# A change to a kernel

A Trainium2 kernel in Tile. Each change is traced through the code before it is run; then its result is given, and at the end why.

## The inputs

From the reference program:

~~~python
D_MODEL = 1024
BATCH = 1
SEQ = 512
DEPTH = 1
GRID_W = 64
D_A = D_MODEL
A_BLOCKS = 16
A_BW = D_A // A_BLOCKS
CONV_W = 4
RG_C = 8.0
N_HEADS = 16
HEAD_DIM = 64
D_B = N_HEADS * HEAD_DIM
WIN_R = 8
WIN_C = 16
IN_SPLITS = (D_A, D_A, D_B, D_B, D_B, D_B, D_MODEL, D_MODEL)
IN_COLS = sum(IN_SPLITS)
EPS = 1e-6
kernel_name = "hybrid_rglru_natten_gated_encoder"
_drawn_inputs = setup_inputs
def setup_inputs(seed: int = 0) -> dict:
    key = jax.random.key(seed)
    ks = jax.random.split(key, 26)
    n = lambda k, shp, s: jax.random.normal(k, shp, jnp.float32) * s
    def lam_init(k):
        a0 = jax.random.uniform(k, (DEPTH, D_A), jnp.float32, 0.9, 0.999)
        u = a0 ** (1.0 / RG_C)
        return jnp.log(u) - jnp.log1p(-u)
    return {
        "x": n(ks[0], (BATCH, SEQ, D_MODEL), 1.0),
        "c": n(ks[1], (BATCH, D_MODEL), 1.0),
        "g_pre": 1.0 + n(ks[2], (DEPTH, D_MODEL), 0.02),
        "w_c": n(ks[3], (DEPTH, D_MODEL, 3 * D_MODEL), D_MODEL ** -0.5),
        "b_c": n(ks[4], (DEPTH, 3 * D_MODEL), 0.02),
        "w_in": n(ks[5], (DEPTH, D_MODEL, IN_COLS), D_MODEL ** -0.5),
        "conv_w": n(ks[6], (DEPTH, CONV_W, D_A), CONV_W ** -0.5),
        "conv_b": n(ks[7], (DEPTH, D_A), 0.02),
        "w_r_f": n(ks[8], (DEPTH, A_BLOCKS, A_BW, A_BW), A_BW ** -0.5),
        "b_r_f": n(ks[9], (DEPTH, D_A), 0.02),
        "w_i_f": n(ks[10], (DEPTH, A_BLOCKS, A_BW, A_BW), A_BW ** -0.5),
        "b_i_f": n(ks[11], (DEPTH, D_A), 0.02),
        "lam_f": lam_init(ks[12]),
        "w_r_b": n(ks[13], (DEPTH, A_BLOCKS, A_BW, A_BW), A_BW ** -0.5),
        "b_r_b": n(ks[14], (DEPTH, D_A), 0.02),
        "w_i_b": n(ks[15], (DEPTH, A_BLOCKS, A_BW, A_BW), A_BW ** -0.5),
        "b_i_b": n(ks[16], (DEPTH, D_A), 0.02),
        "lam_b": lam_init(ks[17]),
        "rpb": n(ks[18], (DEPTH, N_HEADS, 2 * WIN_R - 1, 2 * WIN_C - 1), 0.1),
        "w_pa": n(ks[19], (DEPTH, D_A, D_MODEL), D_A ** -0.5),
        "w_pb": n(ks[20], (DEPTH, D_B, D_MODEL), D_B ** -0.5),
        "w_o": n(ks[21], (DEPTH, D_MODEL, D_MODEL), D_MODEL ** -0.5),
        "g_final": 1.0 + n(ks[22], (D_MODEL,), 0.02),
    }
def setup_inputs(seed=0):
    import zlib
    import numpy as np
    out = dict(_drawn_inputs(seed))
    spreads = {}
    factors = {'g_pre': 3.217,
     'b_r_f': 41.145,
     'b_i_f': 30.907,
     'b_r_b': 44.594,
     'b_i_b': 30.159,
     'rpb': 8.0,
     'g_final': 7.741}
    for name, (base, spread) in spreads.items():
        noise = np.random.default_rng([zlib.crc32(name.encode()), seed]).standard_normal(out[name].shape)
        drawn = base * np.exp(spread * noise) if base else spread * noise
        out[name] = __import__('jax').numpy.asarray(drawn.astype(out[name].dtype))
    for name, factor in factors.items():
        out[name] = (out[name] * factor).astype(out[name].dtype)
    return out
~~~

## The kernel

This version passes the check below.

~~~python
import heapq
import concourse.bass as bass
import concourse.tile as tile
from concourse import mybir
from concourse.masks import make_identity
from concourse._compat import with_exitstack
F32 = mybir.dt.float32
F32R = mybir.dt.float32r
AF = mybir.ActivationFunctionType
ALU = mybir.AluOpType
P = 128
S = 512
D = 1024
KD = D // P
NT = S // P
GW = 64
ROWS = S // GW
NH = 16
RPB_C = 31
RPB_N = 15 * RPB_C
PAD = 16
RPB_L = NH * RPB_N + 2 * PAD
EPS = 1e-6
BIG = 1e30
BLOCKS = [(0, 24, 8), (8, 32, 0), (24, 32, 0), (40, 24, 0)]
class Clock:
    def __init__(self):
        self.now = 0.0
        self.n = 0
        self.heap = []
    def spawn(self, gen, delay=0.0):
        self.n += 1
        heapq.heappush(self.heap, (self.now + delay, self.n, gen))
    def run(self):
        while self.heap and self.heap[0][0] <= self.now:
            _, _, gen = heapq.heappop(self.heap)
            d = next(gen, None)
            if d is not None:
                self.spawn(gen, d)
    def drain(self):
        while self.heap:
            self.now = max(self.now, self.heap[0][0])
            self.run()
@with_exitstack
def layer(ctx, tc, x, par, w_c, bc_gate, w_in, w_blk, rpb, amask, w_pa, w_pb, w_o, g_final, out):
    nc = tc.nc
    cp = ctx.enter_context(tc.tile_pool(name="cp", bufs=1))
    s2 = ctx.enter_context(tc.tile_pool(name="s2", bufs=76))
    wp = ctx.enter_context(tc.tile_pool(name="wp", bufs=3))
    tp = ctx.enter_context(tc.tile_pool(name="tp", bufs=4))
    ps = ctx.enter_context(tc.tile_pool(name="ps", bufs=1, space=bass.MemoryType.PSUM))
    dp = ctx.enter_context(tc.tile_pool(name="dp", bufs=1, space=bass.MemoryType.DRAM))
    ck = Clock()
    cnt = [0]
    def nm(s):
        cnt[0] += 1
        return f"{s}_{cnt[0]}"
    def T2(dt=F32):
        return s2.tile([P, S], dt, tag="s2", name=nm("s2"))
    def bank(tag, bufs):
        return ps.tile([P, 512], F32, tag=tag, name=nm(tag), bufs=bufs)
    def acc():
        return bank("acc", 3)
    def col(name):
        return tp.tile([P, 1], F32, tag=name, name=nm(name), bufs=6)
    def split_lo(eng, lo, src, hi):
        eng.tensor_tensor(lo, src, hi.bitcast(F32), op=ALU.subtract)
    def mm(o, a, b, first, last):
        nc.tensor.matmul(o, a, b, start=first, stop=last)
        n = 1
        for d in b.shape[1:]:
            n *= d
        ck.now += max(n, 256) / 2400.0 + 0.003
    def mm3(o, lh, ll, rh, rl, first, last):
        mm(o, lh, rh, first, False)
        mm(o, lh, rl, False, False)
        mm(o, ll, rh, False, last)
    ident = cp.tile([P, P], F32, name="ident")
    make_identity(nc, ident)
    onesc = cp.tile([P, P], F32, name="onesc")
    nc.gpsimd.memset(onesc, 1.0)
    prm = cp.tile([P, 120], F32, name="prm")
    silc = cp.tile([P, KD], F32, name="silc")
    msk = cp.tile([P, 80], F32, name="msk")
    par_sb = cp.tile([120, P], F32, name="par_sb")
    nc.sync.dma_start(par_sb, par)
    wc4 = w_c[:, 0:2 * D].rearrange("(k p) (s c) -> p k s c", p=P, s=2)
    wc_t, wv_t = {}, {}
    def wc_load(k, q):
        t = wp.tile([P, 4, 2, P], F32, tag="wraw", name=nm("wc"), bufs=5)
        for s in range(2):
            nc.sync.dma_start(t[:, :, s, :], wc4[:, 4 * q:4 * q + 4, s, k * P:(k + 1) * P])
        wc_t[k, q] = t
    def wv_load(k):
        t = wp.tile([P, D], F32, tag=("whi", "wlo")[k % 2], name=nm("wv"), bufs=3)
        nc.sync.dma_start(t, w_in[k * P:(k + 1) * P, 4 * D:5 * D])
        wv_t[k] = t
    xt = []
    for t in range(NT):
        a = wp.tile([P, D], F32, tag=("whi", "wlo")[t % 2], name=nm("xt"), bufs=3)
        nc.sync.dma_start(a, x[t * P:(t + 1) * P, :])
        xt.append(a)
        if t >= 2:
            wc_load(0, t - 2)
    wv_load(0)
    for q in range(2):
        wc_load(1, q)
    wv_load(1)
    pp = bank("pt", 2)
    nc.tensor.transpose(pp[:, :120], par_sb, ident[:120, :120])
    nc.vector.tensor_copy(prm, pp[:, :120])
    nc.scalar.activation(silc, prm[:, 0:8], AF.Sigmoid)
    nc.vector.tensor_tensor(silc, silc, prm[:, 0:8], op=ALU.mult)
    def rstd_of(ssq):
        var = col("var")
        nc.vector.tensor_scalar(var, ssq, 1.0 / D, EPS, op0=ALU.mult, op1=ALU.add)
        sd = col("sd")
        nc.scalar.activation(sd, var, AF.Sqrt)
        r = col("r")
        nc.vector.reciprocal(r, sd)
        q = col("q")
        nc.vector.tensor_tensor(q, r, r, op=ALU.mult)
        nc.vector.scalar_tensor_tensor(q, q, -0.5, var, op0=ALU.mult, op1=ALU.mult)
        r2 = col("r2")
        nc.vector.scalar_tensor_tensor(r2, q, 1.5, r, op0=ALU.add, op1=ALU.mult)
        return r2
    def norm(t):
        ssq = (col("ssq"), col("ssq"))
        junk = (T2(), T2())
        nc.scalar.activation(junk[0], xt[t][:, :512], AF.Square, accum_out=ssq[0])
        nc.vector.tensor_tensor_reduce(out=junk[1], in0=xt[t][:, 512:], in1=xt[t][:, 512:], scale=1.0, scalar=0.0,
                                       op0=ALU.mult, op1=ALU.add, accum_out=ssq[1])
        nc.vector.tensor_tensor(ssq[0], ssq[0], ssq[1], op=ALU.add)
        r = rstd_of(ssq[0])
        nc.vector.tensor_scalar(xt[t], xt[t], r, None, op0=ALU.mult)
    gaccs = {}
    def gemv_ops(k):
        g = [tp.tile([P, 2 * P], F32, tag="gacc", name=nm("gacc"), bufs=6) for _ in range(2)]
        gaccs[k] = g[0]
        for q in range(2):
            for kk in range(4):
                src = wc_t[k, q][:, kk, :, :].rearrange("p s c -> p (s c)")
                sc = silc[:, 4 * q + kk:4 * q + kk + 1]
                t = g[kk % 2]
                if q == 0 and kk < 2:
                    nc.vector.tensor_scalar(t, src, sc, None, op0=ALU.mult)
                else:
                    nc.vector.scalar_tensor_tensor(t, src, sc, t, op0=ALU.mult, op1=ALU.add)
                yield
        nc.vector.tensor_tensor(g[0], g[0], g[1], op=ALU.add)
        yield
    def take(gen, n):
        for _ in range(n):
            next(gen, None)
    gv = [gemv_ops(k) for k in range(KD)]
    for t in range(3):
        norm(t)
    take(gv[0], 4)
    norm(3)
    take(gv[0], 9)
    gp = bank("pt", 2)
    scs, shs = {}, {}
    def gemv_pe(k):
        for s in range(2):
            nc.tensor.matmul(gp[:, 2 * k + s:2 * k + s + 1], gaccs[k][:, s * P:(s + 1) * P], onesc[:, 0:1],
                             start=True, stop=True)
    def modulate(k):
        sc = col("sc")
        nc.vector.tensor_scalar(sc, gp[:, 2 * k + 1:2 * k + 2], prm[:, 24 + k:25 + k], 1.0, op0=ALU.add, op1=ALU.add)
        sh = col("sh")
        nc.vector.tensor_tensor(sh, gp[:, 2 * k:2 * k + 1], prm[:, 16 + k:17 + k], op=ALU.add)
        nc.vector.tensor_tensor(sc, sc, prm[:, 8 + k:9 + k], op=ALU.mult)
        scs[k], shs[k] = sc, sh
    hh, hl = {}, {}
    vh, vl = {}, {}
    xT = {}
    def v_split(k):
        for n in range(2):
            src = wv_t[k][:, n * 512:(n + 1) * 512]
            vh[k, n], vl[k, n] = T2(F32R), T2(F32R)
            nc.scalar.copy(vh[k, n], src)
            split_lo(nc.gpsimd, vl[k, n], src, vh[k, n])
    def h_hi(k):
        nc.scalar.activation(xT[k], xT[k], AF.Identity, bias=shs[k], scale=scs[k])
        hh[k] = T2(F32R)
        nc.scalar.copy(hh[k], xT[k])
    def h_lo(k):
        hl[k] = T2(F32R)
        split_lo(nc.vector, hl[k], xT[k], hh[k])
    def x_transpose(k):
        xp = bank(("s", "acc")[k % 2], (2, 3)[k % 2])
        for t in range(NT):
            nc.tensor.transpose(xp[:, t * P:(t + 1) * P], xt[t][:, k * P:(k + 1) * P], ident)
        xT[k] = T2()
        nc.scalar.copy(xT[k], xp)
    x_transpose(0)
    gemv_pe(0)
    modulate(0)
    h_hi(0)
    h_lo(0)
    v_split(0)
    for k in range(1, KD):
        x_transpose(k)
    VU = [(0, t) for t in range(NT)] + [(1, t) for t in range(NT)]
    NV = 7
    vps = {}
    for u, tag, bufs in zip(VU, ("acc", "acc", "acc", "s", "s", "pv", "pt"), (3, 3, 3, 2, 2, 1, 2)):
        vps[u] = bank(tag, bufs)
    def vmm(u, k):
        n, t = u
        ts = slice(t * P, (t + 1) * P)
        mm3(vps[u], hh[k][:, ts], hl[k][:, ts], vh[k, n], vl[k, n], k == 0, k == KD - 1)
    vscr = dp.tile([2, S, D], F32, name="vscr")
    def vout(u):
        n, t = u
        hi = T2(F32R)
        lo = T2(F32R)
        nc.scalar.copy(hi, vps[u])
        split_lo(nc.vector, lo, vps[u], hi)
        for s, a in ((0, hi), (1, lo)):
            nc.sync.dma_start(vscr[s, t * P:(t + 1) * P, n * 512:(n + 1) * 512], a.bitcast(F32))
    jobs = []
    for i in range(KD):
        jobs += [(w_in, 2 * D + i * P, nc.gpsimd), (w_in, 3 * D + i * P, nc.gpsimd)]
    for i in range(0, KD, 2):
        jobs += [(w_in, c * D + j * P, (nc.vector if c == 5 else nc.gpsimd)) for c in (0, 1, 5) for j in (i, i + 1)]
    for i in range(KD):
        jobs += [(w_in, 7 * D + i * P, nc.gpsimd), (w_pb, i * P, nc.vector),
                 (w_in, 6 * D + i * P, nc.gpsimd), (w_pa, i * P, nc.vector)]
    loaded, split, done = [], [], [0]
    def wahead(nl, ns):
        while len(loaded) < min(len(jobs), nl):
            w, c0, eng = jobs[len(loaded)]
            raw = wp.tile([P, KD, P], F32, tag="wraw", name=nm("wraw"), bufs=5)
            nc.sync.dma_start(raw, w[:, c0:c0 + P].rearrange("(k p) c -> p k c", p=P))
            loaded.append(raw)
        while len(split) < min(len(jobs), ns):
            raw, eng = loaded[len(split)], jobs[len(split)][2]
            hi = wp.tile([P, KD, P], F32R, tag="whi", name=nm("whi"), bufs=3)
            nc.scalar.copy(hi, raw)
            lo = wp.tile([P, KD, P], F32R, tag="wlo", name=nm("wlo"), bufs=3)
            split_lo(eng, lo, raw, hi)
            split.append((hi, lo))
    def proj(w, c0, rh, rl):
        n = done[0]
        assert jobs[n][0] is w and jobs[n][1] == c0
        done[0] += 1
        wahead(n + 4, n + 2)
        hi, lo = split[n]
        o = acc()
        for k in range(KD):
            mm3(o, hi[:, k, :], lo[:, k, :], rh[k], rl[k], k == 0, k == KD - 1)
            ck.run()
        return o
    H = (slice(0, 64), slice(64, 128))
    tok = lambda t: t.rearrange("p (r b c) -> p b r c", b=4, c=16)
    def bias_of(pr):
        raw = T2().rearrange("p (h f) -> p h f", h=2)
        base = RPB_L - 1 - (PAD + 2 * pr * RPB_N + RPB_C * (ROWS - 1) + 7 + 255)
        for h in range(2):
            src = bass.AP(rpb.tensor, rpb.offset + base - h * RPB_N, [[RPB_C, ROWS], [1, 16], [1, 256]])
            nc.sync.dma_start(raw[:, h, :], src)
        return raw
    def bias_ops(raw, res):
        part = list(raw.ap)[0]
        for v0, w, m0 in ((0, 32, 0), (8, 24, 32), (0, 24, 56)):
            nb = T2().rearrange("p (h f) -> p h f", h=2)
            res.append(nb)
            mv = msk[:, m0:m0 + w].unsqueeze(1).to_broadcast([P, ROWS, w])
            for h in range(2):
                view = bass.AP(raw.tensor, raw.offset + h * 256 + 255 - v0, [part, [-RPB_C, ROWS], [-1, w]])
                nc.gpsimd.tensor_tensor(nb[:, h, :ROWS * w].rearrange("p (r c) -> p r c", c=w), mv, view, op=ALU.subtract)
                yield
    nbs = {}
    take(gv[1], 3)
    for k in range(KD):
        if k + 2 < KD:
            for q in range(2):
                wc_load(k + 2, q)
            wv_load(k + 2)
        elif k == KD - 2:
            nc.sync.dma_start(msk, amask)
            raw0 = bias_of(0)
            wahead(2, 0)
        else:
            nbs[0] = []
            take(bias_ops(raw0, nbs[0]), 6)
            wahead(3, 1)
        for m, u in enumerate(VU[:NV]):
            vmm(u, k)
            if m == 0 and k + 1 < KD:
                v_split(k + 1)
            if m == 2 and k + 1 < KD:
                take(gv[k + 1], 9)
                gemv_pe(k + 1)
                modulate(k + 1)
                h_hi(k + 1)
                if k + 2 < KD:
                    take(gv[k + 2], 3)
                h_lo(k + 1)
    vt = {}
    def load_v(n):
        for b, (kc0, w, _) in enumerate(BLOCKS):
            for j in range(2):
                for s in range(2):
                    a = T2(F32R)
                    src = vscr[s].rearrange("(r c) d -> r c d", c=GW)[4 * j:4 * j + 4, kc0:kc0 + w, n * 512:(n + 1) * 512]
                    nc.sync.dma_start(a[:4 * w, :].bitcast(F32), src)
                    vt[n, b, j, s] = a
    for u in VU[:NV]:
        vout(u)
    u = VU[NV]
    vps[u] = bank("pt", 2)
    for k in range(KD):
        vmm(u, k)
        if k == 2:
            wahead(4, 2)
            load_v(0)
    ck.spawn(iter([vout(u)]))
    yatt = []
    hhl, hll = [hh[k] for k in range(KD)], [hl[k] for k in range(KD)]
    hhq, hlq = [tok(t) for t in hhl], [tok(t) for t in hll]
    def q_post(o, qa):
        for h in range(2):
            nc.scalar.activation(qa[h][H[h], :], o[H[h], :], AF.Copy, scale=-0.125)
        for h in range(2):
            nc.vector.scalar_tensor_tensor(qa[h][H[1 - h], :], o[H[h], :], -0.125, qa[h][H[h], :].bitcast(F32),
                                           op0=ALU.mult, op1=ALU.subtract)
        yield
    def k_post(o, ka, kb):
        for h in range(2):
            nc.scalar.copy(ka[h][H[h], :], o[H[h], :])
            nc.sync.dma_start(ka[h][H[1 - h], :].bitcast(F32), ka[h][H[h], :].bitcast(F32))
        for h in range(2):
            split_lo(nc.vector, kb[h][H[h], :], o[H[h], :], ka[h][H[h], :])
            nc.sync.dma_start(kb[h][H[1 - h], :].bitcast(F32), kb[h][H[h], :].bitcast(F32))
        yield
    def block(pr, b, qa, ka, kb, nbt, yt):
        n, off = pr // 4, (pr % 4) * P
        kc0, w, _ = BLOCKS[b]
        nk = ROWS * w
        sp = ps.tile([P, 2, 256], F32, tag="s", name=nm("sp"), bufs=2)
        nb = nbt[(1, 0, 0, 2)[b]]
        pe = T2().rearrange("p (h f) -> p h f", h=2)
        mn = [col("mn") for _ in range(2)]
        sm = [col("sum") for _ in range(2)]
        for h in range(2):
            qv = qa[h][:, b * P:(b + 1) * P]
            for i, kt in enumerate((ka, kb)):
                kv = kt[h].rearrange("p (r c) -> p r c", c=GW)[:, :, kc0:kc0 + w]
                mm(sp[:, h, :nk], qv, kv, i == 0, i == 1)
        for h in range(2):
            nc.vector.tensor_tensor_reduce(out=pe[:, h, :nk], in0=sp[:, h, :nk], in1=nb[:, h, :nk], scale=1.0,
                                           scalar=3e38, op0=ALU.add, op1=ALU.min, accum_out=mn[h])
        yield 0.8
        for h in range(2):
            nc.scalar.activation(pe[:, h, :nk], pe[:, h, :nk], AF.Exp, bias=mn[h], scale=-1.0, accum_out=sm[h])
        yield 1.3
        for h in range(2):
            rc = col("rc")
            nc.vector.reciprocal(rc, sm[h])
            nc.vector.tensor_scalar(pe[:, h, :nk], pe[:, h, :nk], rc, None, op0=ALU.mult)
        yield 1.5
        pt = ps.tile([P, 2, 2, P], F32, tag="pt", name=nm("ptp"), bufs=2)
        for h in range(2):
            for j in range(2):
                nc.tensor.transpose(pt[:4 * w, j, h, :], pe[:, h, j * 4 * w:(j + 1) * 4 * w], ident)
                ck.now += 0.109
        yield 0.4
        ph, pl = (T2(F32R).rearrange("p (j h q) -> p j h q", j=2, h=2) for _ in range(2))
        nc.scalar.copy(ph[:4 * w], pt[:4 * w])
        split_lo(nc.vector, pl[:4 * w], pt[:4 * w], ph[:4 * w])
        yield 2.0
        pv = ps.tile([P, 2, P], F32, tag="pv", name=nm("pvp"), bufs=1)
        for j in range(2):
            a = [vt[n, b, j, s][:4 * w, off:off + P] for s in range(2)]
            mm3(pv, a[0], a[1], ph[:4 * w, j], pl[:4 * w, j], j == 0, j == 1)
        yield 0.9
        for h in range(2):
            dst = yt[H[h], :].rearrange("p (r c) -> p r c", c=GW)[:, :, 16 * b:16 * b + 16]
            nc.vector.tensor_copy(dst, pv[H[h], h, :].rearrange("p (r c) -> p r c", c=16))
    def next_bias(pr):
        raw = bias_of(pr)
        yield 3.0
        nbs[pr] = []
        for _ in bias_ops(raw, nbs[pr]):
            yield 0.6
    lam = prm[:, 104:120]
    lt = [cp.tile([P, 16], F32, name=f"lt{i}") for i in range(5)]
    ab, ee, ss, s_2, pol = lt
    nc.vector.scalar_tensor_tensor(ab, lam, -1.0, lam, op0=ALU.mult, op1=ALU.max)
    nc.scalar.activation(ee, ab, AF.Exp, scale=-1.0)
    nc.vector.tensor_scalar(ss, ee, 2.0, None, op0=ALU.add)
    nc.vector.reciprocal(ss, ss)
    nc.vector.tensor_tensor(ss, ss, ee, op=ALU.mult)
    nc.vector.tensor_tensor(s_2, ss, ss, op=ALU.mult)
    nc.vector.tensor_scalar(pol, s_2, 1.0 / 19, 1.0 / 17, op0=ALU.mult, op1=ALU.add)
    for m in (15, 13, 11, 9, 7, 5, 3, 1):
        nc.vector.tensor_tensor(pol, pol, s_2, op=ALU.mult)
        nc.vector.tensor_scalar(pol, pol, 1.0 / m, None, op0=ALU.add)
    nc.vector.tensor_tensor(pol, pol, ss, op=ALU.mult)
    nc.vector.tensor_scalar(ab, lam, -1.0, 0.0, op0=ALU.mult, op1=ALU.max)
    sp8 = cp.tile([P, 16], F32, name="sp8")
    nc.vector.scalar_tensor_tensor(sp8, pol, 2.0, ab, op0=ALU.mult, op1=ALU.add)
    nc.vector.tensor_scalar(sp8, sp8, 8.0, None, op0=ALU.mult)
    sp8n = cp.tile([P, 16], F32, name="sp8n")
    nc.vector.tensor_scalar(sp8n, sp8, -1.0, None, op0=ALU.mult)
    for pr in range(8):
        qa, ka, kb = ((T2(F32R), T2(F32R)) for _ in range(3))
        if pr:
            ck.spawn(next_bias(pr), 6.0)
        if pr == 4:
            load_v(1)
        ck.spawn(q_post(proj(w_in, 2 * D + pr * P, hhq, hlq), qa), 0.1)
        ck.spawn(k_post(proj(w_in, 3 * D + pr * P, hhl, hll), ka, kb), 0.1)
        if pr == 0:
            nbt = nbs[0]
        else:
            nbt = nbs[pr]
        yt = T2()
        yatt.append(yt)
        for b in range(4):
            ck.spawn(block(pr, b, qa, ka, kb, nbt, yt), 5.0 + 4.0 * b)
    gw = {}
    def load_gates(q):
        raws = []
        for g in range(4):
            raw = T2().rearrange("p (t c) -> p t c", t=4)
            nc.gpsimd.memset(raw, 0.0)
            for e in range(2):
                src = w_blk[g, 8 * q:8 * q + 8].rearrange("(t e) i j -> e i t j", e=2)[e]
                nc.sync.dma_start(raw[e * 64:(e + 1) * 64, :, e * 64:(e + 1) * 64], src)
            raws.append(raw)
            yield 1.0
        for g in range(4):
            hi, lo = T2(F32R), T2(F32R)
            rf = raws[g].rearrange("p t c -> p (t c)")
            nc.scalar.copy(hi, rf)
            split_lo(nc.gpsimd, lo, rf, hi)
            for t in range(4):
                gw[g, 4 * q + t] = (hi[:, t * P:(t + 1) * P], lo[:, t * P:(t + 1) * P])
            yield 1.0
    yah, yal, ybh, ybl = {}, {}, {}, {}
    st = {}
    def xa_post(i, o, wait):
        xc = T2()
        nc.scalar.activation(xc, o, AF.Identity, bias=prm[:, 64 + i:65 + i], scale=prm[:, 48 + i:49 + i])
        for j, dd in ((0, -2), (1, -1), (3, 1)):
            wcol = prm[:, 32 + 8 * j + i:33 + 8 * j + i]
            a, b = (xc[:, -dd:], o[:, :dd]) if dd < 0 else (xc[:, :-dd], o[:, dd:])
            nc.vector.scalar_tensor_tensor(a, b, wcol, a, op0=ALU.mult, op1=ALU.add)
        yield 2.6
        xh, xl = T2(F32R), T2(F32R)
        nc.scalar.copy(xh, xc)
        split_lo(nc.vector, xl, xc, xh)
        yield wait
        ri = []
        for g in range(4):
            gp = bank(("s", "pt")[g % 2], 2)
            wh, wl = gw[g, i]
            mm3(gp, wh, wl, xh, xl, True, True)
            yield 0.1
            a = T2()
            nc.scalar.activation(a, gp, AF.Sigmoid, bias=prm[:, 72 + 8 * g + i:73 + 8 * g + i])
            ri.append(a)
        st[i, "ri"] = ri
        yield 2.0
        for g in (1, 3):
            nc.gpsimd.tensor_tensor(ri[g], ri[g], xc, op=ALU.mult)
    def silu(z, res, key):
        t = T2()
        nc.scalar.activation(t, z, AF.Sigmoid)
        nc.vector.tensor_tensor(t, z, t, op=ALU.mult)
        res[key] = t
        yield
    def zb_post(i, z):
        t = T2()
        nc.scalar.activation(t, z, AF.Sigmoid)
        nc.vector.tensor_tensor(t, z, t, op=ALU.mult)
        nc.vector.tensor_tensor(t, t, yatt[i], op=ALU.mult)
        yield 1.6
        ybh[i], ybl[i] = T2(F32R), T2(F32R)
        nc.scalar.copy(ybh[i], t)
        split_lo(nc.vector, ybl[i], t, ybh[i])
    def recur(tiles):
        dec = {}
        for i in tiles:
            for d in range(2):
                r, ig = st[i, "ri"][2 * d:2 * d + 2]
                c = 8 * d + i
                a, a2 = T2(), T2()
                nc.scalar.activation(a, r, AF.Exp, scale=sp8n[:, c:c + 1])
                nc.scalar.activation(r, r, AF.Tanh, scale=sp8[:, c:c + 1])
                yield 1.1
                nc.vector.tensor_tensor(a2, a, a, op=ALU.mult)
                nc.vector.scalar_tensor_tensor(r, a2, 1.0, r, op0=ALU.add, op1=ALU.mult)
                dec[i, d] = (a, a2, r, ig)
        yield 1.0
        for i in tiles:
            hs = []
            for d in range(2):
                a, u, gq, ig = dec[i, d]
                nc.scalar.activation(gq, gq, AF.Sqrt)
                yield 0.6
                nc.vector.tensor_tensor(u, gq, ig, op=ALU.mult)
                f = (lambda t: t) if d == 0 else (lambda t: t[:, ::-1])
                nc.vector.tensor_tensor_scan(f(ig), f(a), f(u), initial=0.0, op0=ALU.mult, op1=ALU.add)
                hs.append(ig)
            nc.gpsimd.tensor_tensor(hs[0], hs[0], hs[1], op=ALU.add)
            st[i, "h"] = hs[0]
        for i in tiles:
            yield 1.8
            y = st[i, "z"]
            nc.vector.tensor_tensor(y, y, st[i, "h"], op=ALU.mult)
            yah[i], yal[i] = T2(F32R), T2(F32R)
            nc.scalar.copy(yah[i], y)
            split_lo(nc.vector, yal[i], y, yah[i])
        for i in tiles:
            del st[i, "ri"], st[i, "h"], st[i, "z"]
    for g in range(4):
        tiles = (2 * g, 2 * g + 1)
        if g % 2 == 0:
            ck.spawn(load_gates(g // 2), 0.0)
        for m, i in enumerate(tiles):
            ck.spawn(xa_post(i, proj(w_in, i * P, hhl, hll), 5.5 - 2.0 * m), 0.1)
        for i in tiles:
            ck.spawn(silu(proj(w_in, D + i * P, hhl, hll), st, (i, "z")), 0.1)
        for i in tiles:
            ck.spawn(zb_post(i, proj(w_in, 5 * D + i * P, hhl, hll)), 0.1)
        ck.spawn(recur(tiles), 0.2)
    gate, gfin = [], []
    def gate_row():
        g = (T2(), T2())
        for kk in range(KD):
            for n in range(2):
                wr = T2()
                nc.sync.dma_start(wr, w_c[kk * P:(kk + 1) * P, 2 * D + n * 512:2 * D + (n + 1) * 512])
                yield 2.0
                if kk == 0:
                    nc.vector.tensor_scalar(g[n], wr, silc[:, 0:1], None, op0=ALU.mult)
                else:
                    nc.vector.scalar_tensor_tensor(g[n], wr, silc[:, kk:kk + 1], g[n], op0=ALU.mult, op1=ALU.add)
        for n in range(2):
            o = bank("pt", 2)
            yield 1.0
            nc.tensor.matmul(o, onesc, g[n], start=True, stop=True)
            ck.now += 0.86
            bcg = T2()
            nc.sync.dma_start(bcg, bc_gate[n * 512:(n + 1) * 512].partition_broadcast(P))
            nc.vector.tensor_tensor(bcg, o, bcg, op=ALU.add)
            gate.append(bcg)
            gf = T2()
            nc.sync.dma_start(gf, g_final[n * 512:(n + 1) * 512].partition_broadcast(P))
            gfin.append(gf)
    mh, ml = {}, {}
    woh, wol = {}, {}
    def sig_post(o, t):
        nc.scalar.activation(t, o, AF.Sigmoid)
        yield
    def mul_post(o, t):
        nc.vector.tensor_tensor(t, t, o, op=ALU.mult)
        yield
    def merge_post(i, o, t, t0):
        nc.vector.tensor_tensor(t, t, o, op=ALU.mult)
        nc.vector.tensor_tensor(t, t, t0, op=ALU.add)
        yield 1.3
        mh[i], ml[i] = T2(F32R), T2(F32R)
        nc.scalar.copy(mh[i], t)
        split_lo(nc.vector, ml[i], t, mh[i])
    def load_wo():
        for n in range(2):
            for k in range(KD):
                raw = wp.tile([P, 512], F32, tag="wraw", name=nm("wo"), bufs=5)
                nc.sync.dma_start(raw, w_o[k * P:(k + 1) * P, n * 512:(n + 1) * 512])
                yield 2.2
                woh[k, n], wol[k, n] = T2(F32R), T2(F32R)
                nc.scalar.copy(woh[k, n], raw)
                split_lo(nc.vector, wol[k, n], raw, woh[k, n])
    order = [range(KD)]
    for i in range(KD):
        if i == 0:
            ck.spawn(gate_row(), 8.0)
        if i == KD - 1:
            ck.spawn(load_wo(), 10.0)
        ts = []
        for w, gc, rh, rl in ((w_pb, 7 * D, ybh, ybl), (w_pa, 6 * D, yah, yal)):
            t = T2()
            ts.append(t)
            ck.spawn(sig_post(proj(w_in, gc + i * P, hhl, hll), t), 0.1)
            o = proj(w, i * P, rh, rl)
            if len(ts) == 1:
                ck.spawn(mul_post(o, t), 0.1)
            else:
                ck.spawn(merge_post(i, o, t, ts[0]), 0.1)
    yo, sq = {}, {}
    def epi(t, c0, w, o, last):
        n = c0 // 512
        gs = slice(c0 - n * 512, c0 - n * 512 + w)
        ts = slice(t * P, (t + 1) * P)
        xres, y = T2()[:, :w], T2()[:, :w]
        nc.sync.dma_start(xres, x[ts, c0:c0 + w])
        yield 0.1
        nc.vector.tensor_tensor(y, o, gate[n][:, gs], op=ALU.mult)
        nc.vector.tensor_tensor(y, y, xres, op=ALU.add)
        ssq = col("ssqo")
        nc.scalar.activation(xres, y, AF.Square, accum_out=ssq)
        if t in sq:
            nc.vector.tensor_tensor(ssq, ssq, sq[t], op=ALU.add)
        sq[t] = ssq
        yo.setdefault(t, []).append((c0, w, y))
        if not last:
            nc.vector.tensor_tensor(y, y, gfin[n][:, gs], op=ALU.mult)
            return
        r = rstd_of(ssq)
        for m, (c, wd, y) in enumerate(reversed(yo[t])):
            if m == 0:
                nc.vector.scalar_tensor_tensor(y, y, r, gfin[n][:, gs], op0=ALU.mult, op1=ALU.mult)
            elif m == 1:
                nc.scalar.activation(y, y, AF.Copy, scale=r)
            else:
                nc.vector.tensor_scalar(y, y, r, None, op0=ALU.mult)
            nc.sync.dma_start(out[ts, c:c + wd], y)
    pos = [acc(), acc(), acc(), bank("pv", 1)]
    for k in range(KD):
        while (k, 0) not in woh or k not in mh:
            ck.now += 0.2
            ck.run()
        for t in range(NT):
            ts = slice(t * P, (t + 1) * P)
            mm3(pos[t], mh[k][:, ts], ml[k][:, ts], woh[k, 0], wol[k, 0], k == 0, k == KD - 1)
            ck.run()
    for t in range(NT):
        ck.spawn(epi(t, 0, 512, pos[t], False), 0.7 * t)
    for t in range(NT):
        ts = slice(t * P, (t + 1) * P)
        for h in range(1 + (t == NT - 1)):
            w = 256 if t == NT - 1 else 512
            cs = slice(h * 256, h * 256 + w)
            o = bank(("s", "pt")[t % 2], 2)
            for k in range(KD):
                while (k, 1) not in woh:
                    ck.now += 0.2
                    ck.run()
                mm3(o[:, :w], mh[k][:, ts], ml[k][:, ts], woh[k, 1][:, cs], wol[k, 1][:, cs], k == 0, k == KD - 1)
                ck.run()
            ck.spawn(epi(t, 512 + h * 256, w, o[:, :w], t < NT - 1 or h == 1), 0.0)
    ck.drain()
    prev = {}
    for ins in nc.cur_bb.bb.instructions:
        if ins.engine in prev:
            tc.add_manual_dep(ins, prev[ins.engine].name,
                              mybir.DependencyInfo(mybir.DependencyClass.NoSync, mybir.DependencyReason.DATA),
                              reason="order")
        prev[ins.engine] = ins
_OUT_SHAPE = (1, S, D)
def _mask():
    import numpy as np
    i = np.arange(16)[:, None]
    v = np.arange(32)[None, :]
    inner = (v - i >= 0) & (v - i <= 15)
    kc = np.arange(24)[None, :]
    lo = np.maximum(i - 8, 0)
    left = (kc >= lo) & (kc <= lo + 15)
    hi = np.minimum(i, 8)
    right = (kc >= hi) & (kc <= hi + 15)
    ok = np.concatenate([inner, left, right], axis=1)
    return np.tile(np.where(ok, 0.0, BIG).astype(np.float32), (ROWS, 1))
def kernel(**inputs):
    import numpy as np
    import concourse.bacc as _bacc
    from concourse.bass_utils import run_bass_kernel_spmd as _run
    a = {k: np.ascontiguousarray(v) for k, v in inputs.items()}
    f = lambda n: a[n].reshape(-1)
    par = np.concatenate([
        f("c"), f("g_pre"), f("b_c")[:2 * D], f("conv_w"), f("conv_b"),
        f("b_r_f"), f("b_i_f"), f("b_r_b"), f("b_i_b"), f("lam_f"), f("lam_b"),
    ]).reshape(120, P)
    pad = np.zeros((1, PAD), np.float32)
    arrays = {
        "x": a["x"].reshape(S, D),
        "par": par,
        "w_c": a["w_c"].reshape(D, 3 * D),
        "bc_gate": f("b_c")[2 * D:].copy(),
        "w_in": a["w_in"].reshape(D, 8 * D),
        "w_blk": np.stack([a[n].reshape(16, 64, 64) for n in ("w_r_f", "w_i_f", "w_r_b", "w_i_b")]),
        "rpb": np.concatenate([pad, f("rpb")[None, ::-1], pad], axis=1),
        "amask": _mask(),
        "w_pa": a["w_pa"].reshape(D, D),
        "w_pb": a["w_pb"].reshape(D, D),
        "w_o": a["w_o"].reshape(D, D),
        "g_final": f("g_final"),
    }
    nc = _bacc.Bacc("TRN2", target_bir_lowering=False, num_devices=1)
    feed, args = {}, []
    for n, v in arrays.items():
        v = np.ascontiguousarray(v)
        feed[f"in_{n}_dram"] = v
        args.append(nc.dram_tensor(f"in_{n}_dram", v.shape, mybir.dt.from_np(v.dtype), kind="ExternalInput").ap())
    args.append(nc.dram_tensor("out_0_dram", (S, D), F32, kind="ExternalOutput").ap())
    with tile.TileContext(nc) as tc:
        layer(tc, *args)
    r = _run(nc, [feed], core_ids=[0])
    return r.results[0]["out_0_dram"].reshape(_OUT_SHAPE)
~~~

## The check

Each version is built for the chip and then run in the instruction-level simulator with its race detector on. The run must end, and the outputs must be finite and agree with the reference within bounds. A version can fail by a data race, a semaphore race, a deadlock, NaN or inf, wrong values, a read of memory that it has not written, or a refusal by the build. The simulator fills memory that was never written with NaN and refuses most reads of bytes that still belong to an earlier tile. Tile gives a tile its slot at its first write; tiles of one tag take their slots in the order in which the code first writes them, while other ready work may be reordered; a deadlock over slots is found when the kernel is built.

## Change 1, to the kernel above

~~~diff
--- before.py
+++ after.py
@@ -79,6 +79,8 @@
     make_identity(nc, ident)
     onesc = cp.tile([P, P], F32, name="onesc")
     nc.gpsimd.memset(onesc, 1.0)
+    epsc = cp.tile([P, 1], F32, name="epsc")
+    nc.gpsimd.memset(epsc, EPS)
     prm = cp.tile([P, 120], F32, name="prm")
     silc = cp.tile([P, KD], F32, name="silc")
     msk = cp.tile([P, 80], F32, name="msk")
@@ -111,28 +113,23 @@
     nc.vector.tensor_copy(prm, pp[:, :120])
     nc.scalar.activation(silc, prm[:, 0:8], AF.Sigmoid)
     nc.vector.tensor_tensor(silc, silc, prm[:, 0:8], op=ALU.mult)
-    def rstd_of(ssq):
-        var = col("var")
+    def rstd_of(ssq, n=1):
+        sd = tp.tile([P, n], F32, tag="sd", name=nm("sd"), bufs=6)
+        nc.scalar.activation(sd, ssq, AF.Sqrt, bias=epsc, scale=1.0 / D)
+        var = tp.tile([P, n], F32, tag="var", name=nm("var"), bufs=6)
         nc.vector.tensor_scalar(var, ssq, 1.0 / D, EPS, op0=ALU.mult, op1=ALU.add)
-        sd = col("sd")
-        nc.scalar.activation(sd, var, AF.Sqrt)
-        r = col("r")
+        r = tp.tile([P, n], F32, tag="r", name=nm("r"), bufs=6)
         nc.vector.reciprocal(r, sd)
-        q = col("q")
+        q = tp.tile([P, n], F32, tag="q", name=nm("q"), bufs=6)
         nc.vector.tensor_tensor(q, r, r, op=ALU.mult)
         nc.vector.scalar_tensor_tensor(q, q, -0.5, var, op0=ALU.mult, op1=ALU.mult)
-        r2 = col("r2")
+        r2 = tp.tile([P, n], F32, tag="r2", name=nm("r2"), bufs=6)
         nc.vector.scalar_tensor_tensor(r2, q, 1.5, r, op0=ALU.add, op1=ALU.mult)
         return r2
-    def norm(t):
-        ssq = (col("ssq"), col("ssq"))
-        junk = (T2(), T2())
-        nc.scalar.activation(junk[0], xt[t][:, :512], AF.Square, accum_out=ssq[0])
-        nc.vector.tensor_tensor_reduce(out=junk[1], in0=xt[t][:, 512:], in1=xt[t][:, 512:], scale=1.0, scalar=0.0,
-                                       op0=ALU.mult, op1=ALU.add, accum_out=ssq[1])
-        nc.vector.tensor_tensor(ssq[0], ssq[0], ssq[1], op=ALU.add)
-        r = rstd_of(ssq[0])
-        nc.vector.tensor_scalar(xt[t], xt[t], r, None, op0=ALU.mult)
+    def squares(t, qa, qd):
+        nc.scalar.activation(T2(), xt[t][:, :512], AF.Square, accum_out=qa)
+        nc.vector.tensor_tensor_reduce(out=T2(), in0=xt[t][:, 512:], in1=xt[t][:, 512:], scale=1.0, scalar=0.0,
+                                       op0=ALU.mult, op1=ALU.add, accum_out=qd)
     gaccs = {}
     def gemv_ops(k):
         g = [tp.tile([P, 2 * P], F32, tag="gacc", name=nm("gacc"), bufs=6) for _ in range(2)]
@@ -153,11 +150,22 @@
         for _ in range(n):
             next(gen, None)
     gv = [gemv_ops(k) for k in range(KD)]
+    qa3, qd3 = (tp.tile([P, 3], F32, tag="ssq3", name=nm("ssq3"), bufs=2) for _ in range(2))
     for t in range(3):
-        norm(t)
+        squares(t, qa3[:, t:t + 1], qd3[:, t:t + 1])
+    nc.vector.tensor_tensor(qa3, qa3, qd3, op=ALU.add)
+    r3 = rstd_of(qa3, 3)
+    nc.vector.tensor_scalar(xt[0], xt[0], r3[:, 0:1], None, op0=ALU.mult)
+    nc.scalar.activation(xt[1], xt[1], AF.Copy, scale=r3[:, 1:2])
     take(gv[0], 4)
-    norm(3)
+    qa1, qd1 = col("ssq"), col("ssq")
+    squares(3, qa1, qd1)
+    nc.vector.tensor_tensor(qa1, qa1, qd1, op=ALU.add)
+    r1 = rstd_of(qa1)
+    nc.scalar.activation(xt[2], xt[2], AF.Copy, scale=r3[:, 2:3])
+    nc.vector.tensor_scalar(xt[3][:, :P], xt[3][:, :P], r1, None, op0=ALU.mult)
     take(gv[0], 9)
+    nc.vector.tensor_scalar(xt[3][:, P:], xt[3][:, P:], r1, None, op0=ALU.mult)
     gp = bank("pt", 2)
     scs, shs = {}, {}
     def gemv_pe(k):
@@ -210,7 +218,7 @@
         n, t = u
         ts = slice(t * P, (t + 1) * P)
         mm3(vps[u], hh[k][:, ts], hl[k][:, ts], vh[k, n], vl[k, n], k == 0, k == KD - 1)
-    vscr = dp.tile([2, S, D], F32, name="vscr")
+    vscr = dp.tile([4, S, 2, 256], F32, name="vscr")
     def vout(u):
         n, t = u
         hi = T2(F32R)
@@ -218,15 +226,16 @@
         nc.scalar.copy(hi, vps[u])
         split_lo(nc.vector, lo, vps[u], hi)
         for s, a in ((0, hi), (1, lo)):
-            nc.sync.dma_start(vscr[s, t * P:(t + 1) * P, n * 512:(n + 1) * 512], a.bitcast(F32))
+            nc.sync.dma_start(vscr[2 * n:2 * n + 2, t * P:(t + 1) * P, s, :].rearrange("g t c -> t g c"),
+                              a.bitcast(F32).rearrange("p (g c) -> p g c", g=2))
     jobs = []
     for i in range(KD):
         jobs += [(w_in, 2 * D + i * P, nc.gpsimd), (w_in, 3 * D + i * P, nc.gpsimd)]
     for i in range(0, KD, 2):
         jobs += [(w_in, c * D + j * P, (nc.vector if c == 5 else nc.gpsimd)) for c in (0, 1, 5) for j in (i, i + 1)]
-    for i in range(KD):
-        jobs += [(w_in, 7 * D + i * P, nc.gpsimd), (w_pb, i * P, nc.vector),
-                 (w_in, 6 * D + i * P, nc.gpsimd), (w_pa, i * P, nc.vector)]
+    MERGE = [(0, 0), (1, 0), (0, 1), (1, 1)] + [(i, c) for i in range(2, KD) for c in range(2)]
+    for i, c in MERGE:
+        jobs += [(w_in, (7 - c) * D + i * P, nc.gpsimd), ((w_pb, w_pa)[c], i * P, nc.vector)]
     loaded, split, done = [], [], [0]
     def wahead(nl, ns):
         while len(loaded) < min(len(jobs), nl):
@@ -293,20 +302,21 @@
             if m == 2 and k + 1 < KD:
                 take(gv[k + 1], 9)
                 gemv_pe(k + 1)
+                if k + 2 < KD:
+                    take(gv[k + 2], 2)
                 modulate(k + 1)
                 h_hi(k + 1)
                 if k + 2 < KD:
-                    take(gv[k + 2], 3)
+                    take(gv[k + 2], 2)
                 h_lo(k + 1)
     vt = {}
-    def load_v(n):
-        for b, (kc0, w, _) in enumerate(BLOCKS):
-            for j in range(2):
-                for s in range(2):
-                    a = T2(F32R)
-                    src = vscr[s].rearrange("(r c) d -> r c d", c=GW)[4 * j:4 * j + 4, kc0:kc0 + w, n * 512:(n + 1) * 512]
-                    nc.sync.dma_start(a[:4 * w, :].bitcast(F32), src)
-                    vt[n, b, j, s] = a
+    def load_v(g, b):
+        kc0, w, _ = BLOCKS[b]
+        for j in range(2):
+            a = T2(F32R)
+            src = vscr[g].rearrange("(r c) s d -> r c (s d)", c=GW)[4 * j:4 * j + 4, kc0:kc0 + w, :]
+            nc.sync.dma_start(a[:4 * w, :].bitcast(F32), src)
+            vt[g, b, j] = a
     for u in VU[:NV]:
         vout(u)
     u = VU[NV]
@@ -315,7 +325,8 @@
         vmm(u, k)
         if k == 2:
             wahead(4, 2)
-            load_v(0)
+            for b in range(4):
+                load_v(0, b)
     ck.spawn(iter([vout(u)]))
     yatt = []
     hhl, hll = [hh[k] for k in range(KD)], [hl[k] for k in range(KD)]
@@ -336,7 +347,7 @@
             nc.sync.dma_start(kb[h][H[1 - h], :].bitcast(F32), kb[h][H[h], :].bitcast(F32))
         yield
     def block(pr, b, qa, ka, kb, nbt, yt):
-        n, off = pr // 4, (pr % 4) * P
+        off = (pr % 2) * P
         kc0, w, _ = BLOCKS[b]
         nk = ROWS * w
         sp = ps.tile([P, 2, 256], F32, tag="s", name=nm("sp"), bufs=2)
@@ -360,7 +371,7 @@
             rc = col("rc")
             nc.vector.reciprocal(rc, sm[h])
             nc.vector.tensor_scalar(pe[:, h, :nk], pe[:, h, :nk], rc, None, op0=ALU.mult)
-        yield 1.5
+        yield 2.0
         pt = ps.tile([P, 2, 2, P], F32, tag="pt", name=nm("ptp"), bufs=2)
         for h in range(2):
             for j in range(2):
@@ -370,11 +381,13 @@
         ph, pl = (T2(F32R).rearrange("p (j h q) -> p j h q", j=2, h=2) for _ in range(2))
         nc.scalar.copy(ph[:4 * w], pt[:4 * w])
         split_lo(nc.vector, pl[:4 * w], pt[:4 * w], ph[:4 * w])
-        yield 2.0
+        yield 3.0
         pv = ps.tile([P, 2, P], F32, tag="pv", name=nm("pvp"), bufs=1)
         for j in range(2):
-            a = [vt[n, b, j, s][:4 * w, off:off + P] for s in range(2)]
+            a = [vt[pr // 2, b, j][:4 * w, s * 256 + off:s * 256 + off + P] for s in range(2)]
             mm3(pv, a[0], a[1], ph[:4 * w, j], pl[:4 * w, j], j == 0, j == 1)
+        if pr in (1, 3, 5):
+            load_v(pr // 2 + 1, b)
         yield 0.9
         for h in range(2):
             dst = yt[H[h], :].rearrange("p (r c) -> p r c", c=GW)[:, :, 16 * b:16 * b + 16]
@@ -403,14 +416,14 @@
     sp8 = cp.tile([P, 16], F32, name="sp8")
     nc.vector.scalar_tensor_tensor(sp8, pol, 2.0, ab, op0=ALU.mult, op1=ALU.add)
     nc.vector.tensor_scalar(sp8, sp8, 8.0, None, op0=ALU.mult)
+    sp4 = cp.tile([P, 16], F32, name="sp4")
+    nc.vector.tensor_scalar(sp4, sp8, 0.5, None, op0=ALU.mult)
     sp8n = cp.tile([P, 16], F32, name="sp8n")
     nc.vector.tensor_scalar(sp8n, sp8, -1.0, None, op0=ALU.mult)
     for pr in range(8):
         qa, ka, kb = ((T2(F32R), T2(F32R)) for _ in range(3))
         if pr:
             ck.spawn(next_bias(pr), 6.0)
-        if pr == 4:
-            load_v(1)
         ck.spawn(q_post(proj(w_in, 2 * D + pr * P, hhq, hlq), qa), 0.1)
         ck.spawn(k_post(proj(w_in, 3 * D + pr * P, hhl, hll), ka, kb), 0.1)
         if pr == 0:
@@ -420,7 +433,7 @@
         yt = T2()
         yatt.append(yt)
         for b in range(4):
-            ck.spawn(block(pr, b, qa, ka, kb, nbt, yt), 5.0 + 4.0 * b)
+            ck.spawn(block(pr, b, qa, ka, kb, nbt, yt), (9.0 if pr == 0 else 5.5) + 4.0 * b)
     gw = {}
     def load_gates(q):
         raws = []
@@ -486,26 +499,25 @@
         dec = {}
         for i in tiles:
             for d in range(2):
-                r, ig = st[i, "ri"][2 * d:2 * d + 2]
+                r = st[i, "ri"][2 * d]
                 c = 8 * d + i
-                a, a2 = T2(), T2()
+                a = T2()
                 nc.scalar.activation(a, r, AF.Exp, scale=sp8n[:, c:c + 1])
-                nc.scalar.activation(r, r, AF.Tanh, scale=sp8[:, c:c + 1])
+                nc.scalar.activation(r, r, AF.Tanh, scale=sp4[:, c:c + 1])
+                dec[i, d] = a
                 yield 1.1
-                nc.vector.tensor_tensor(a2, a, a, op=ALU.mult)
-                nc.vector.scalar_tensor_tensor(r, a2, 1.0, r, op0=ALU.add, op1=ALU.mult)
-                dec[i, d] = (a, a2, r, ig)
-        yield 1.0
         for i in tiles:
-            hs = []
             for d in range(2):
-                a, u, gq, ig = dec[i, d]
-                nc.scalar.activation(gq, gq, AF.Sqrt)
+                r, u = st[i, "ri"][2 * d:2 * d + 2]
+                a = dec[i, d]
+                nc.scalar.activation(r, r, AF.Sqrt)
                 yield 0.6
-                nc.vector.tensor_tensor(u, gq, ig, op=ALU.mult)
+                nc.vector.scalar_tensor_tensor(r, a, 1.0, r, op0=ALU.add, op1=ALU.mult)
+                nc.vector.tensor_tensor(u, u, r, op=ALU.mult)
                 f = (lambda t: t) if d == 0 else (lambda t: t[:, ::-1])
-                nc.vector.tensor_tensor_scan(f(ig), f(a), f(u), initial=0.0, op0=ALU.mult, op1=ALU.add)
-                hs.append(ig)
+                nc.vector.tensor_tensor_scan(f(r), f(a), f(u), initial=0.0, op0=ALU.mult, op1=ALU.add)
+                yield 1.0
+            hs = st[i, "ri"][0], st[i, "ri"][2]
             nc.gpsimd.tensor_tensor(hs[0], hs[0], hs[1], op=ALU.add)
             st[i, "h"] = hs[0]
         for i in tiles:
@@ -554,6 +566,7 @@
             gfin.append(gf)
     mh, ml = {}, {}
     woh, wol = {}, {}
+    xres = {}
     def sig_post(o, t):
         nc.scalar.activation(t, o, AF.Sigmoid)
         yield
@@ -572,38 +585,40 @@
             for k in range(KD):
                 raw = wp.tile([P, 512], F32, tag="wraw", name=nm("wo"), bufs=5)
                 nc.sync.dma_start(raw, w_o[k * P:(k + 1) * P, n * 512:(n + 1) * 512])
-                yield 2.2
+                yield 1.5
                 woh[k, n], wol[k, n] = T2(F32R), T2(F32R)
                 nc.scalar.copy(woh[k, n], raw)
                 split_lo(nc.vector, wol[k, n], raw, woh[k, n])
-    order = [range(KD)]
-    for i in range(KD):
-        if i == 0:
-            ck.spawn(gate_row(), 8.0)
-        if i == KD - 1:
-            ck.spawn(load_wo(), 10.0)
-        ts = []
-        for w, gc, rh, rl in ((w_pb, 7 * D, ybh, ybl), (w_pa, 6 * D, yah, yal)):
-            t = T2()
-            ts.append(t)
-            ck.spawn(sig_post(proj(w_in, gc + i * P, hhl, hll), t), 0.1)
-            o = proj(w, i * P, rh, rl)
-            if len(ts) == 1:
-                ck.spawn(mul_post(o, t), 0.1)
-            else:
-                ck.spawn(merge_post(i, o, t, ts[0]), 0.1)
+    ts = {}
+    def half(i, c):
+        w, gc, rh, rl = ((w_pb, 7 * D, ybh, ybl), (w_pa, 6 * D, yah, yal))[c]
+        t = ts[i, c] = T2()
+        ck.spawn(sig_post(proj(w_in, gc + i * P, hhl, hll), t), 0.1)
+        o = proj(w, i * P, rh, rl)
+        if c == 0:
+            ck.spawn(mul_post(o, t), 0.1)
+        else:
+            ck.spawn(merge_post(i, o, t, ts[i, 0]), 0.1)
+    ck.spawn(gate_row(), 20.0)
+    for i, c in MERGE:
+        if (i, c) == MERGE[-2]:
+            ck.spawn(load_wo(), 8.0)
+            for t in range(NT):
+                for n in range(2):
+                    xres[t, n] = T2()
+                    nc.sync.dma_start(xres[t, n], x[t * P:(t + 1) * P, n * 512:(n + 1) * 512])
+        half(i, c)
     yo, sq = {}, {}
     def epi(t, c0, w, o, last):
         n = c0 // 512
         gs = slice(c0 - n * 512, c0 - n * 512 + w)
         ts = slice(t * P, (t + 1) * P)
-        xres, y = T2()[:, :w], T2()[:, :w]
-        nc.sync.dma_start(xres, x[ts, c0:c0 + w])
+        xr, y = xres[t, n][:, gs], T2()[:, :w]
         yield 0.1
         nc.vector.tensor_tensor(y, o, gate[n][:, gs], op=ALU.mult)
-        nc.vector.tensor_tensor(y, y, xres, op=ALU.add)
+        nc.vector.tensor_tensor(y, y, xr, op=ALU.add)
         ssq = col("ssqo")
-        nc.scalar.activation(xres, y, AF.Square, accum_out=ssq)
+        nc.scalar.activation(xr, y, AF.Square, accum_out=ssq)
         if t in sq:
             nc.vector.tensor_tensor(ssq, ssq, sq[t], op=ALU.add)
         sq[t] = ssq
~~~

### Trace

1. Hunks in order.
- `epsc` [P,1] in `cp`.
- `rstd_of` takes width n; `norm` becomes `squares`; `ssq3` tag, bufs 2.
- Head: three rows share one rstd; `xt` scaling is split over engines.
- `vscr` becomes [4,S,2,256]; `vout`, `load_v` and the `vt` keys follow.
- `MERGE` reorders `jobs`.
- gemv takes 2+2.
- `block`: yields 1.5→2.0 and 2.0→3.0, with `load_v(pr//2+1, b)` inside.
- `sp4`; block spawn offset 9.0 for pr 0, else 5.5.
- `recur` rewritten.
- `xres` preloaded (8 s2 tiles); `load_wo` and `gate_row` retimed; `half`; `epi`.

2. Head. `memset(epsc, EPS)` precedes its first use as a bias. The Trainium skill (ScalarE) gives func(scale·in+bias), so `sd` is sqrt(ssq/D+EPS), as before. `qa3` columns 0..2 are all written before the add. Does `x_transpose(0)` read an unscaled `xt[3]`? It follows both `xt[3]` scalings in the code. Closed.

3. gemv. Four takes of `gv[k+2]` reach only q=0, and `wc_t[k+2,0]` was loaded at the top of trip k. Then `take(…, 9)` exhausts the nine steps. At most four `gacc` tiles of six are live. Closed.

4. `vscr`. `vout` writes groups 2n and 2n+1 with shape [128,2,256] on both sides. `load_v` views [4,w,512] with s·256+d. pr=3 reads group 1, off=128: columns 384..511, which are heads 6 and 7. Group 1 is loaded in `block(1,b)` after the last use of `vt[0,b,j]`, and `block(2,b)` runs later. Closed.

5. `recur`. With x = sp8·r and a = e^-x, tanh(x/2) = (1-a)/(1+a). Then sqrt of it times (1+a) is sqrt(1-a²), equal to the old factor. `u` is `ri[1]` or `ri[3]`, already times `xc`; the scan writes `r` after its last read. `hs` takes `ri[0]` and `ri[2]`. For tiles (6,7) it spans about 17.5 clock units, and w_pa of `half(0,1)` starts near 26. Closed.

6. `MERGE` and s2 slots. The (7-c)*D order matches `half`, so the asserts hold. At `MERGE[-2]`: hh/hl 16, ya/yb 32, mh/ml 12, `ts[6,*]` 2, gate/gfin 4, xres 8 = 74. `merge_post(6)` frees `ts[6,0]`, then adds two: 75. After `ts[6,1]` goes and `ts[7,0]` comes: 75. The first `woh` pair comes no earlier than 9.5, after at least 12 yb tiles had their last read. 76 suffices.

7. PSUM tag "pv", bufs=1. The retimed blocks change the code order. Can a second `pvp` be written before the first is copied out? The clock has to be run by hand. Costs: proj trip 3·(512/2400+0.003)=0.649; scores 4·0.10967=0.439; transposes 0.436; PV 6·0.10967=0.658. Time 0 is the end of pr 0's projections. Call pr 0's blocks A0..A3, due 9, 13, 17, 21.

8. pr 1 projections. Trip 14 at 9.086 runs A0 scores (now 9.525). Trip 15: 10.174. Trip 16: 10.823, A0 exp, next 12.123. Pr 1's blocks B0..B3 are due 16.323, 20.323, 24.323, 28.323.

9. pr 2 projections, trips 1 to 10:
- 11.472, 12.121: nothing.
- 12.770: A0 normalise, next 14.770.
- 13.419: A1 scores (13.857).
- 14.506: nothing.
- 15.155: A1 exp; A0 transposes (15.591).
- 16.240: A0 split, next 19.240.
- 16.889: B0 scores (17.328), A1 normalise, A2 scores (17.767).
- 18.416: B0 exp.
- 19.065: A2 exp.

10. Trip 11, 19.714: A0 PV (20.372, copy due 21.272), A1 transposes (20.808), B0 normalise (next 22.808), B1 scores (21.246), A2 normalise (next 23.246), A3 scores (21.685), A1 split (next 24.685), A0 copy. No overlap on "pv" here.

11. Later trips:
- 12, 22.334: B1 exp.
- 13, 22.983: A3 exp, B0 transposes (23.419), A2 transposes (23.855), B1 normalise (next 25.855), B0 split (next 26.855).
- 14, 24.504: A2 split (next 27.504), A3 normalise (next 26.504), B2 scores (24.943), A1 PV (25.601, copy due 26.501).

12. Trip 15, 26.250, in heap order: B2 exp (next 27.550), B1 transposes (26.686), A1 copy, A3 transposes (27.122), B0 PV (27.780, copy due 28.680), B1 split, A2 PV (due 27.504; now 28.438), A3 split, B2 normalise, B3 scores (due 28.323; now 28.877), then B0 copy. So A2's `pvp` is first written in the code before B0's `tensor_copy(dst, pv[…])`.

13. Does that order close a cycle, or only stall? "pv" has one slot, so A2's first PV matmul waits for B0's copies. B3's score matmuls stand behind A2's PV on TensorE. B3's `tensor_tensor_reduce` on `sp` needs those scores, and it stands before B0's copies on VectorE. The Trainium skill (PSUM page) says VectorE's queue is strict FIFO and matmuls start in program order. Could the scheduler lift B0's copies ahead? The closing loop `prev[ins.engine]` with `add_manual_dep(… reason="order")` pins each engine to code order. The cycle is A2 PV → B0 copy → B3 reduce → B3 scores → A2 PV.

14. Is it a matter of rounding? The only very close miss, 12.121 against 12.123, is two trips of 0.649 against `yield 1.3`, so rounding does not decide it. The deciding ones are A2 due 27.504 at 27.780 and B3 due 28.323 at 28.438. Had B3 slipped one trip, the heap would still pop it before B0's 28.680. The old offsets and yields, run the same way, also overlap two PVs near 26.0, but only exp and transposes fall between the second PV and the first copy, so no VectorE instruction there needs a later matmul. The method is consistent with that version passing.

15. `epi`. `xr` is `xres[t,n][:, gs]`, written by DMA before use. For t=3 the halves 0:256 and 256:512 are disjoint, so the junk Square output harms nothing. `ts` is reassigned to a slice only after the last `half`. Closed.

16. Weighing. Values, layouts and s2 space close. The one fault is the cycle over the single "pv" slot among pr 0's and pr 1's blocks. Pinned engine orders make it independent of the schedule, and the build finds it. The remaining doubt is the hand simulation of the clock. Forecast: deadlock.

Verdict before the run: it deadlocks (chance of passing: 17 in 100).

### Result

The version deadlocked.

~~~text
DeadlockException: Deadlock detected!
Tile pvp_317_1310 (needed by I-1311, InstMatmult from kernel.py::69) is waiting for a slot of tag 'pv' of pool 'ps' (bufs=1); all of that tag's slots are held by pvp_312_1295.
If the tiles on a line above must be live at the same time, raise bufs= for their tag or give some of them another tag.
  line 715, in kernel: with tile.TileContext(nc) as tc:
~~~

## Trying a fix

Step 13 found this cycle: `pvp_317_1310`, needed by I-1311, waits for the one 'pv' slot held by `pvp_312_1295`; these are likely A2's and B0's tiles. Removing `yield 0.9` keeps each block's copies beside its PV matmuls, whatever the block offsets.

~~~diff
--- before.py
+++ after.py
@@ -389,5 +389,4 @@
         if pr in (1, 3, 5):
             load_v(pr // 2 + 1, b)
-        yield 0.9
         for h in range(2):
             dst = yt[H[h], :].rearrange("p (r c) -> p r c", c=GW)[:, :, 16 * b:16 * b + 16]
~~~

No other block can now run between a `pvp`'s matmuls and its copies, so every wait on the 'pv' slot points back in the code. The clock and all other yields stay as they were, and no tile is added; each `yt` is only first written slightly earlier. The remaining risk is a later, hidden wait on "pt", where the delayed blocks of pr 7 may meet the gate matmuls of `xa_post`. A pass is likely. Chance of passing: 84 in 100.

The patched version passed the check.

The pass confirms that with the PV products and their copies emitted together the slot no longer deadlocks, and that no second fault which the check finds was hidden; the feared wait on "pt" did not appear. The patched version was not run on a chip. It cures the fault and keeps the rest of the change. It gives up the gap in which other work could be emitted ahead of the copies on VectorE. The block offsets are another place to mend, untested.

## Why change 1 failed

The rule comes from the code: the `prev[ins.engine]` loop holds each engine to emission order, so a slot's release must not stand behind work that needs the slot's next tile. Before the change two `pvp` tiles also overlapped, by hand count, but no VectorE instruction needing a later matmul stood before the first copy.

On a chip. The build stops while the instructions are being ordered, so no program exists and nothing reaches a chip.

The trace in hindsight. The forecast of a deadlock was right. Steps 12 and 13 decided it; a recount gives the same order, with PV dues 26.855 and 27.504 and the first copy due 28.680.

Step 14 is false in "only exp and transposes fall between the second PV and the first copy": with the old numbers the exp is due about 26.197, before the second PV's 26.309, so only `block(1, 1)`'s transposes fall there. Its conclusion stands.

The deadlock on tag 'pv' bears out the hand-run clock that step 16 doubted, though the message does not name the blocks.

To carry over. When delays change in a kernel whose generators emit code by a modelled clock and whose engine orders are pinned, run the clock by hand for the tags with few slots, the one-slot PSUM tag first. Check whether a tile's first write is emitted before the last read that frees its slot, and whether an instruction ahead of that read on the reading engine depends on work that the writing engine does after that write.
